# A change to a kernel

A Trainium2 kernel in Tile for eight cores. Each change is traced through the code before it is run; then its result is given, and at the end why.

## The inputs

From the reference program:

~~~python
D_MODEL = 1024
BATCH = 1
SEQ = 1024
DEPTH = 1
D_MIX = D_MODEL
D_CONV = D_MIX // 2
N_CONV_HEADS = 8
CONV_WIDTH = 31
D_POOL = D_MIX - D_CONV
POOL_WINDOWS = (2, 4, 8, 16)
N_POOL_GROUPS = len(POOL_WINDOWS)
POOL_GROUP_DIM = D_POOL // N_POOL_GROUPS
D_IN = 2 * D_CONV + D_POOL
D_FF = 2816
FFN_CONV_WIDTH = 3
EPS = 1e-6
kernel_name = "hybrid_conformer_pool_convffn_block"
_drawn_inputs = setup_float32
def setup_float32(seed: int = 0) -> dict:
    key = jax.random.key(0)
    ks = jax.random.split(key, 17)
    f32 = jnp.float32
    L = DEPTH
    def nrm(k, shape, scale):
        return jax.random.normal(k, shape, f32) * scale
    return {
        "x": jax.random.normal(ks[0], (BATCH, SEQ, D_MODEL), f32),
        "norm_mix_g": 1.0 + nrm(ks[1], (L, D_MODEL), 0.05),
        "w_in": nrm(ks[2], (L, D_MODEL, D_IN), D_MODEL ** -0.5),
        "conv_a_w": nrm(ks[3], (L, CONV_WIDTH, D_CONV), CONV_WIDTH ** -0.5),
        "conv_a_b": nrm(ks[4], (L, D_CONV), 0.02),
        "ln_a_g": 1.0 + nrm(ks[5], (L, D_CONV), 0.05),
        "ln_a_b": nrm(ks[6], (L, D_CONV), 0.02),
        "pool_w": nrm(ks[7], (L, N_POOL_GROUPS, POOL_GROUP_DIM, POOL_GROUP_DIM), POOL_GROUP_DIM ** -0.5),
        "pool_scale": 1.0 + nrm(ks[8], (L, D_POOL), 0.1),
        "w_out": nrm(ks[9], (L, D_MIX, D_MODEL), D_MIX ** -0.5),
        "norm_ffn_g": 1.0 + nrm(ks[10], (L, D_MODEL), 0.05),
        "w_up": nrm(ks[11], (L, D_MODEL, 2 * D_FF), D_MODEL ** -0.5),
        "conv_f_w": nrm(ks[12], (L, FFN_CONV_WIDTH, D_FF), FFN_CONV_WIDTH ** -0.5),
        "conv_f_b": nrm(ks[13], (L, D_FF), 0.02),
        "w_down": nrm(ks[14], (L, D_FF, D_MODEL), D_FF ** -0.5),
        "norm_final_g": 1.0 + nrm(ks[15], (D_MODEL,), 0.05),
    }
def setup_float32(seed=0):
    import zlib
    import numpy as np
    out = dict(_drawn_inputs(seed))
    spreads = {}
    factors = {'conv_a_b': 3.925, 'ln_a_b': 7.258, 'conv_f_b': 6.64}
    for name, (base, spread) in spreads.items():
        noise = np.random.default_rng([zlib.crc32(name.encode()), seed]).standard_normal(out[name].shape)
        drawn = base * np.exp(spread * noise) if base else spread * noise
        out[name] = __import__('jax').numpy.asarray(drawn.astype(out[name].dtype))
    for name, factor in factors.items():
        out[name] = (out[name] * factor).astype(out[name].dtype)
    return out
def setup_inputs():
    return {k: jnp.asarray(v).astype(jnp.bfloat16) for k, v in setup_float32(0).items()}
~~~

## The kernel

This version passes the check below. Lines that stand in the diff are not repeated here, as marked.

~~~python
import ml_dtypes
import numpy as np
from concourse import mybir, bass
from concourse.masks import make_identity
from concourse.replica_groups import get_cc_xor_peer_info
BF = mybir.dt.bfloat16
F32 = mybir.dt.float32
ACT = mybir.ActivationFunctionType
ALU = mybir.AluOpType
ET = mybir.EngineType
EPS = 1e-6
WINDOWS = (2, 4, 8, 16)
FFH = 1408
NT = 11
TABW = 2 * 288
def input_shard_spec():
    return {
        "w_down": (None, "core_a", None),
        "conv_f_w": (None, None, "core_a"),
        "conv_f_b": (None, "core_a"),
        "conv_a_w": (None, None, "hbm"),
        "conv_a_b": (None, "hbm"),
        "pool_w": (None, "hbm", None, None),
        "pool_scale": (None, "hbm"),
    }
def _table():
    t = np.zeros((8, 128, TABW), np.float32)
    for r in range(8):
        first = r < 2
        for gs in range(2):
            w = WINDOWS[2 * (r % 2) + gs]
            base = 288 * gs
            for o in range(-2, 256):
                if first and o < 0:
                    continue
                cnt = min(o + 1, w) if first else w
                for s in range(o - w + 1, o + 1):
                    if first and s < 0:
                        continue
                    v = 1.0 / cnt - (1.0 if s == o else 0.0)
                    if s < 0:
                        for j in range(4):
                            t[r, 32 * j + 32 + s, base + o + 2] = v
                    elif s < 128:
                        if o < 143:
                            t[r, s, base + 17 + o] = v
                    else:
                        t[r, s - 128, base + 160 + o - 128] = v
    return t.reshape(8 * 128, TABW).astype(ml_dtypes.bfloat16)
def _masks():
    t = np.ones((8, 128, 2), np.float32)
    t[0:2, :, 0] = 0.0
    t[0, :, 1] = 0.0
    return t.reshape(8 * 128, 2)
def kernel(tc, ins, outs):
    nc = tc.nc
    PE = nc.tensor
# ... lines 58 to 69 stand in the diff
        def peer(arm, x):
            p = get_cc_xor_peer_info(arm.logical, x, node_id_4=arm.node_id_4)
            return dict(pid=p.peer_pid, routing_id=p.peer_routing_id, dma_engine_mask=p.peer_dma_mask)
        def rows(nm):
# ... lines 74 to 79 stand in the diff
        vt1 = sb.tile([64, 128], BF, name="vt1")
        vt2 = sb.tile([62, 128], BF, name="vt2")
# ... lines 82 to 119 stand in the diff
        wv = sb.tile([128, 8, FFH], BF, name="wv")
        wd = sb.tile([128, NT, 1024], BF, name="wd", tag="wbig")
        wdd = ins["w_down"][0].rearrange("(k p) n -> p k n", p=128)
        gfin = sb.tile([128, 1024], BF, name="gfin")
# ... lines 124 to 148 stand in the diff
        V.memset(Wp[:], 0.0)
# ... lines 150 to 157 stand in the diff
        rbF = sb.tile([128, 2, 130], F32, name="rbF")
        precv = sb.tile([128, 2, 1024], BF, name="precv")
# ... lines 160 to 175 stand in the diff
                A.activation(Wp[32 * s:32 * s + 32, :, :, q0:8].rearrange("p j c q -> p j q c"),
# ... lines 177 to 303 stand in the diff
                V.tensor_copy(t[:, 0:2], pv[:, bass.ds(hv * 2 + c, 2)])
                V.tensor_copy(t[:, 2:4], pv[:, bass.ds(c + 2 - hv * 2, 2)])
            px = [bank(i, [128, 3, 130], F32, f"px{i}") for i in range(3)]
# ... lines 307 to 399 stand in the diff
            G.tensor_tensor(out=r2[:], in0=v2[:], in1=mhalf[:, 0:2], op=ALU.pow)
            dg2 = sb.tile([128, 130], F32, name="dg2")
            V.tensor_scalar(out=dg2[:, 2:130], in0=ident[:], scalar1=r2[:, 1:2], scalar2=None, op0=ALU.mult)
# ... lines 403 to 480 stand in the diff
~~~

## The check

Each version is built for the chip and then run in the instruction-level simulator with its race detector on. The run must end, and the outputs must be finite and agree with the reference within bounds. A version can fail by a data race, a semaphore race, a deadlock, NaN or inf, wrong values, a read of memory that it has not written, or a refusal by the build. The simulator fills memory that was never written with NaN and refuses most reads of bytes that still belong to an earlier tile. Tile gives a tile its slot at its first write; tiles of one tag take their slots in the order in which the code first writes them, while other ready work may be reordered; a deadlock over slots is found when the kernel is built.

## Change 1, to the kernel above

~~~diff
--- before.py
+++ after.py
@@ -58,12 +58,13 @@
     V = nc.vector
     A = nc.scalar
     G = nc.gpsimd
+    SP = nc.sync
     tab_d = nc.inline_tensor(_table(), name="postab")
     msk_d = nc.inline_tensor(_masks(), name="posmask")
     with (
         tc.tile_pool(name="sb", bufs=1) as sb,
         tc.tile_pool(name="ps", bufs=1, space=bass.MemoryType.PSUM) as ps,
-        tc.manual_schedule(engines={ET.PE}),
+        tc.manual_schedule(engines={ET.PE, ET.DVE, ET.Activation, ET.Pool, ET.SP}),
     ):
         def bank(i, shape, dt=F32, name=None):
             return ps.tile(shape, dt, tag=f"b{i}", name=name or f"bk{i}")
@@ -74,6 +75,12 @@
             return ins[nm][0].rearrange("(k p) -> k p", p=128)
         def after(dma, inst):
             tc.add_manual_dep(dma.ins, inst.ins.name, mybir.DependencyInfo(mybir.DependencyClass.Sync, mybir.DependencyReason.DATA), reason="load pacing")
+        def mm(out, lhsT, rhs, start, stop):
+            return PE.matmul(out, lhsT, rhs, start=start, stop=stop, skip_group_check=True)
+        def scaled(eng, out, in_, col):
+            if eng is A:
+                return A.activation(out, in_, ACT.Copy, scale=col)
+            return eng.tensor_scalar(out=out, in0=in_, scalar1=col, scalar2=None, op0=ALU.mult)
         ident = sb.tile([128, 128], BF, name="ident")
         make_identity(nc, ident[:])
         vt0 = sb.tile([8, 128], BF, name="vt0")
@@ -82,38 +89,38 @@
         A.dma_start(out=vt0[:], in_=rows("norm_mix_g"))
         A.dma_start(out=vt2[:], in_=ins["conv_a_w"][0].rearrange("k (c p) -> (k c) p", p=128))
         A.preload_act_table_set("silu_and_others")
-        for r0, nm, n in ((0, "norm_ffn_g", 8), (8, "conv_a_b", 2), (10, "pool_scale", 2), (12, "ln_a_g", 4), (16, "ln_a_b", 4), (20, "conv_f_b", 11)):
+        small = [(0, "norm_ffn_g", 8), (8, "conv_a_b", 2), (10, "pool_scale", 2), (12, "ln_a_g", 4), (16, "ln_a_b", 4), (20, "conv_f_b", 11)]
+        for r0, nm, n in small[:3]:
             G.dma_start(out=vt1[r0:r0 + n, :], in_=rows(nm))
-        G.dma_start(out=vt1[31:64, :], in_=ins["conv_f_w"][0].rearrange("k (c p) -> (k c) p", p=128))
-        pid = nc.sync.partition_id()
+        pid = SP.partition_id()
         xp = sb.tile([128, 2, 1024], BF, name="xp")
         xh = sb.tile([32, 1024], BF, name="xh")
-        nc.sync.dma_start(out=xp[:, 0, :], in_=ins["x"][0, bass.ds((pid // 2) * 256, 128), :])
-        nc.sync.dma_start(out=xp[:, 1, :], in_=ins["x"][0, bass.ds((pid // 2) * 256 + 128, 128), :])
-        nc.sync.dma_start(out=xh[:], in_=ins["x"][0, bass.ds((((pid // 2) + 3) % 4) * 256 + 224, 32), :])
+        SP.dma_start(out=xp[:, 0, :], in_=ins["x"][0, bass.ds((pid // 2) * 256, 128), :])
+        SP.dma_start(out=xp[:, 1, :], in_=ins["x"][0, bass.ds((pid // 2) * 256 + 128, 128), :])
+        SP.dma_start(out=xh[:], in_=ins["x"][0, bass.ds((((pid // 2) + 3) % 4) * 256 + 224, 32), :])
         tabm = sb.tile([128, 2], F32, name="tabm")
         w_in = sb.tile([128, 8, 3, 256], BF, name="w_in", tag="wbig")
         wi = ins["w_in"][0].rearrange("(k p) n -> p k n", p=128)
         hs = pid % 2
         for j, c in ((0, 512), (1, 0), (2, 1024)):
             for k in (0, 4):
-                nc.sync.dma_start(out=w_in[:, k:k + 4, j, :], in_=wi[:, k:k + 4, bass.ds(hs * 256 + c, 256)])
+                SP.dma_start(out=w_in[:, k:k + 4, j, :], in_=wi[:, k:k + 4, bass.ds(hs * 256 + c, 256)])
             if j == 0:
-                nc.sync.dma_start(out=tabm[:], in_=msk_d[bass.ds(pid * 128, 128), :])
+                SP.dma_start(out=tabm[:], in_=msk_d[bass.ds(pid * 128, 128), :])
         tab = sb.tile([128, TABW], BF, name="tab")
-        nc.sync.dma_start(out=tab[:], in_=tab_d[bass.ds(pid * 128, 128), :])
+        SP.dma_start(out=tab[:], in_=tab_d[bass.ds(pid * 128, 128), :])
         pw = sb.tile([128, 2, 128], BF, name="pw")
-        nc.sync.dma_start(out=pw[:], in_=ins["pool_w"][0].rearrange("g c d -> c g d"))
+        SP.dma_start(out=pw[:], in_=ins["pool_w"][0].rearrange("g c d -> c g d"))
+        xo = sb.tile([128, 1024], BF, name="xo")
+        xo2 = sb.tile([2, 1024], BF, name="xo2")
+        SP.dma_start(out=xo[:], in_=ins["x"][0, bass.ds(pid * 128, 128), :])
+        SP.dma_start(out=xo2[:], in_=ins["x"][0, bass.ds(((pid + 7) % 8) * 128 + 126, 2), :])
         w_out = sb.tile([128, 8, 1024], BF, name="w_out")
         wo = ins["w_out"][0].rearrange("(k p) n -> p k n", p=128)
-        nc.sync.dma_start(out=w_out[:, 4:6, :], in_=wo[:, bass.ds(hs * 2 + 4, 2), :])
-        nc.sync.dma_start(out=w_out[:, 6:8, :], in_=wo[:, bass.ds(6 - hs * 2, 2), :])
-        xo = sb.tile([128, 1024], BF, name="xo")
-        xo2 = sb.tile([2, 1024], BF, name="xo2")
-        nc.sync.dma_start(out=xo[:], in_=ins["x"][0, bass.ds(pid * 128, 128), :])
-        nc.sync.dma_start(out=xo2[:], in_=ins["x"][0, bass.ds(((pid + 7) % 8) * 128 + 126, 2), :])
-        nc.sync.dma_start(out=w_out[:, 0:2, :], in_=wo[:, bass.ds(hs * 2, 2), :])
-        nc.sync.dma_start(out=w_out[:, 2:4, :], in_=wo[:, bass.ds(2 - hs * 2, 2), :])
+        SP.dma_start(out=w_out[:, 4:6, :], in_=wo[:, bass.ds(hs * 2 + 4, 2), :])
+        SP.dma_start(out=w_out[:, 6:8, :], in_=wo[:, bass.ds(6 - hs * 2, 2), :])
+        SP.dma_start(out=w_out[:, 0:2, :], in_=wo[:, bass.ds(hs * 2, 2), :])
+        SP.dma_start(out=w_out[:, 2:4, :], in_=wo[:, bass.ds(2 - hs * 2, 2), :])
         half = pid // 4
         wu = ins["w_up"][0].rearrange("(k p) n -> p k n", p=128)
         wg = sb.tile([128, 8, FFH], BF, name="wg")
@@ -124,25 +131,22 @@
         def load_up(c0, cn, inst=None):
             s, n = c0 * 128, cn * 128
             for w, o in ((wg, 0), (wv, 2816)):
-                d = nc.sync.dma_start(out=w[:, :, s:s + n], in_=wu[:, :, bass.ds(half * FFH + (o + s), n)])
+                d = SP.dma_start(out=w[:, :, s:s + n], in_=wu[:, :, bass.ds(half * FFH + (o + s), n)])
                 if inst is not None:
                     after(d, inst)
         def load_down(c0, cn):
-            nc.sync.dma_start(out=wd[:, c0:c0 + cn, :], in_=wdd[:, c0:c0 + cn, :])
+            SP.dma_start(out=wd[:, c0:c0 + cn, :], in_=wdd[:, c0:c0 + cn, :])
         load_up(0, 2)
         hv = V.partition_id() % 2
         ha = A.partition_id() % 2
-        eye4 = sb.tile([128, 32], BF, name="eye4")
-        for s in range(4):
-            V.tensor_copy(eye4[32 * s:32 * s + 32, :], ident[32 * s:32 * s + 32, 32 * s:32 * s + 32])
+        wz = sb.tile([128, 512], BF, name="wz")
+        V.memset(wz[:], 0.0)
         o512 = sb.tile([128, 128], BF, name="o512")
         V.memset(o512[:], 1.0 / 512)
         o1024 = sb.tile([128, 1], BF, name="o1024")
         V.memset(o1024[:], 1.0 / 1024)
         onesf = sb.tile([128, 128], F32, name="onesf")
         V.memset(onesf[:], 1.0)
-        wz = sb.tile([128, 512], BF, name="wz")
-        V.memset(wz[:], 0.0)
         mhalf = sb.tile([128, 3], F32, name="mhalf")
         V.memset(mhalf[:], -0.5)
         Wp = sb.tile([128, 4, 2, 8], F32, name="Wp")
@@ -150,8 +154,10 @@
         R = sb.tile([128, 4, 2, 288], BF, name="R")
         for s in range(1, 4):
             V.memset(R[32 * s:32 * s + 32, :, :, 0:8 * s], 0.0)
+        eye4 = sb.tile([128, 32], BF, name="eye4")
+        for s in range(4):
+            V.tensor_copy(eye4[32 * s:32 * s + 32, :], ident[32 * s:32 * s + 32, 32 * s:32 * s + 32])
         x1z = sb.tile([128, 8, 2, 128], BF, name="x1z")
-        V.memset(x1z[:, :, :, 64:128], 0.0)
         yr = sb.tile([128, 4, 130], BF, name="yr")
         ysend = sb.tile([128, 4, 130], BF, name="ysend")
         h2 = sb.tile([128, 2, 8, 130], BF, name="h2")
@@ -160,16 +166,20 @@
         every = sb.tile([128, 4, 2, 1024], BF, name="every")
         psend = sb.tile([128, 2, 1024], BF, name="psend")
         ob = sb.tile([128, 2, 1024], BF, name="ob")
-        with tc.collective(replica_groups=[list(range(8))], shared_outs=[yr[:], h2[:], rbF[:], precv[:], every[:]], sems=10) as cc:
+        with tc.collective(replica_groups=[list(range(8))], shared_outs=[yr[:], h2[:], rbF[:], precv[:], every[:]], sems=11) as cc:
             def warm(b, n, name):
                 t = bank(b, [128, 512], F32, name)
                 for _ in range(n):
                     PE.matmul(t[:], wz[:, 0:128], wz[:], start=True, stop=True)
-            warm(7, 7, "warm0")
+            warm(7, 5, "warm0")
+            gmp = bank(4, [128, 8], BF, "gmp")
+            PE.transpose(gmp[:], vt0[:], ident[0:8, 0:8])
+            gm = sb.tile([128, 8], F32, name="gm")
+            V.tensor_copy(gm[:], gmp[:])
             wps = bank(3, [128, 4, 62], F32, "wps")
             for s in range(4):
                 for j in range(4):
-                    PE.matmul(wps[32 * s:32 * s + 32, j, :], vt2[:, 32 * j:32 * j + 32], ident[0:62, 0:62], start=(j == 0), stop=True, skip_group_check=True)
+                    mm(wps[32 * s:32 * s + 32, j, :], vt2[:, 32 * j:32 * j + 32], ident[0:62, 0:62], j == 0, True)
             for s in range(4):
                 q0 = 1 if s == 3 else 0
                 k0 = 23 - 8 * s + q0
@@ -177,127 +187,130 @@
                              wps[32 * s:32 * s + 32, :, 2 * k0:2 * (k0 + 8 - q0)].rearrange("p j (q c) -> p j q c", c=2), ACT.Copy, scale=0.5)
             S = sb.tile([128, 4, 16, 32], BF, name="S")
             for j in range(4):
-                G.tensor_tensor(
+                (V if j < 2 else G).tensor_tensor(
                     out=S[:, j, :, :], in0=eye4[:].unsqueeze(1).broadcast_to([128, 16, 32]),
                     in1=Wp[:, j, :, :].rearrange("p c q -> p (c q)").unsqueeze(2).broadcast_to([128, 16, 32]), op=ALU.mult)
-            gmp = bank(4, [128, 8], BF, "gmp")
-            PE.transpose(gmp[:], vt0[:], ident[0:8, 0:8])
-            gm = sb.tile([128, 8], F32, name="gm")
-            V.tensor_copy(gm[:], gmp[:])
+            warm(7, 2, "warm1")
             pt = [bank(i, [128, 3, 288], BF, f"pt{i}") for i in range(3)]
             for c0, cn, src in ((32, 128, xp[:, 0, :]), (160, 128, xp[:, 1, :]), (0, 32, xh[:])):
                 for k in range(8):
                     PE.transpose(pt[k // 3][:, k % 3, c0:c0 + cn], src[:, k * 128:k * 128 + 128], ident[0:cn, 0:cn])
-            pv = sb.tile([128, 64], F32, name="pv")
-            gf = pv[:, 0:8]
-            cab, psc = pv[:, 8:10], pv[:, 10:12]
-            cfb, cfw = pv[:, 20:31], pv[:, 31:64]
-            hT = sb.tile([128, 8, 288], BF, name="hT")
-            for k in range(8):
-                if k % 2:
-                    A.activation(hT[:, k, :], pt[k // 3][:, k % 3, :], ACT.Copy, scale=gm[:, k:k + 1])
-                else:
-                    V.tensor_scalar(out=hT[:, k, :], in0=pt[k // 3][:, k % 3, :], scalar1=gm[:, k:k + 1], scalar2=None, op0=ALU.mult)
+            warm(7, 3, "warm2")
             junk = sb.tile([128, 1024], BF, name="junk")
             junk2 = sb.tile([128, 1024], BF, name="junk2")
             ss = sb.tile([128, 3], F32, name="ss")
-            A.activation(junk[:], xp[:, 0, :], ACT.Square, accum_out=ss[:, 0:1])
-            V.scalar_tensor_tensor(out=junk2[:], in0=xp[:, 1, :], scalar=1.0, in1=xp[:, 1, :], op0=ALU.mult, op1=ALU.mult, accum_out=ss[:, 1:2])
-            A.activation(junk[0:32, :], xh[:], ACT.Square, accum_out=ss[0:32, 2:3])
+            A.activation(junk[:], xp[:, 0, :], ACT.Square, scale=1.0 / 32, accum_out=ss[:, 0:1])
+            V.scalar_tensor_tensor(out=junk2[:], in0=xp[:, 1, :], scalar=1.0 / 1024, in1=xp[:, 1, :], op0=ALU.mult, op1=ALU.mult, accum_out=ss[:, 1:2])
+            A.activation(junk[0:32, :], xh[:], ACT.Square, scale=1.0 / 32, accum_out=ss[0:32, 2:3])
             for j in range(1, 4):
-                V.tensor_copy(ss[32 * j:32 * j + 32, 2:3], ss[0:32, 2:3])
+                G.tensor_copy(ss[32 * j:32 * j + 32, 2:3], ss[0:32, 2:3])
             ms = sb.tile([128, 3], F32, name="ms")
-            V.tensor_scalar(out=ms[:], in0=ss[:], scalar1=1.0 / 1024, scalar2=EPS, op0=ALU.mult, op1=ALU.add)
+            G.tensor_scalar(out=ms[:], in0=ss[:], scalar1=EPS, scalar2=None, op0=ALU.add)
             rs = sb.tile([128, 3], F32, name="rs")
             G.tensor_tensor(out=rs[:], in0=ms[:], in1=mhalf[:], op=ALU.pow)
+            for r0, nm, n in small[3:]:
+                G.dma_start(out=vt1[r0:r0 + n, :], in_=rows(nm))
+            G.dma_start(out=vt1[31:64, :], in_=ins["conv_f_w"][0].rearrange("k (c p) -> (k c) p", p=128))
+            G.memset(x1z[:, :, :, 64:128], 0.0)
+            hT = sb.tile([128, 8, 288], BF, name="hT")
+            for k in range(8):
+                scaled(A if k % 2 else V, hT[:, k, :], pt[k // 3][:, k % 3, :], gm[:, k:k + 1])
             dgx = sb.tile([128, 288], F32, name="dgx")
             V.tensor_scalar(out=dgx[:, 32:160], in0=ident[:], scalar1=rs[:, 0:1], scalar2=None, op0=ALU.mult)
             V.tensor_scalar(out=dgx[:, 160:288], in0=ident[:], scalar1=rs[:, 1:2], scalar2=None, op0=ALU.mult)
             V.tensor_scalar(out=dgx[0:32, 0:32], in0=ident[0:32, 0:32], scalar1=rs[0:32, 2:3], scalar2=tabm[0:32, 0:1], op0=ALU.mult, op1=ALU.mult)
-            pg = [bank(4 + m, [128, 288], F32, f"ig{m}") for m in range(2)]
-            pl = [bank(6 + m, [128, 288], F32, f"iv{m}") for m in range(2)]
+            ig = [bank(4 + m, [128, 288], F32, f"ig{m}") for m in range(2)]
+            iv = [bank(6 + m, [128, 288], F32, f"iv{m}") for m in range(2)]
             for k in range(8):
                 for m in range(2):
-                    PE.matmul(pg[m][:], w_in[:, k, 0, m * 128:m * 128 + 128], hT[:, k, :], start=(k == 0), stop=(k == 7))
-            pvp = bank(2, [128, 64], BF, "pvp")
-            PE.transpose(pvp[:], vt1[:], ident[0:64, 0:64])
-            V.tensor_copy(pv[:], pvp[:])
+                    mm(ig[m][:], w_in[:, k, 0, m * 128:m * 128 + 128], hT[:, k, :], k == 0, k == 7)
             rb = bank(3, [128, 288], F32, "rb")
-            PE.matmul(rb[:, 32:288], onesf[:], dgx[:, 32:288], start=True, stop=False, skip_group_check=True)
-            PE.matmul(rb[:, 0:32], onesf[0:32, :], dgx[0:32, 0:32], start=False, stop=True, skip_group_check=True)
+            mm(rb[:, 32:288], onesf[:], dgx[:, 32:288], True, False)
+            mm(rb[:, 0:32], onesf[0:32, :], dgx[0:32, 0:32], False, True)
             rbs = sb.tile([128, 288], F32, name="rbs")
             A.copy(rbs[:], rb[:])
             for m in range(2):
                 for k in range(8):
-                    PE.matmul(pl[m][:], w_in[:, k, 1, m * 128:m * 128 + 128], hT[:, k, :], start=(k == 0), stop=(k == 7))
+                    mm(iv[m][:], w_in[:, k, 1, m * 128:m * 128 + 128], hT[:, k, :], k == 0, k == 7)
+            pvp = bank(2, [128, 64], BF, "pvp")
+            PE.transpose(pvp[:], vt1[:], ident[0:64, 0:64])
             hh = sb.tile([128, 2, 288], BF, name="hh")
             gn = sb.tile([128, 2, 288], F32, name="gn")
             vr = sb.tile([128, 2, 288], F32, name="vr")
             for m in range(2):
-                V.tensor_tensor(out=gn[:, m, :], in0=pg[m][:], in1=rbs[:], op=ALU.mult)
+                V.tensor_tensor(out=gn[:, m, :], in0=ig[m][:], in1=rbs[:], op=ALU.mult)
                 A.activation(gn[:, m, :], gn[:, m, :], ACT.Tanh, scale=0.5)
-            for m in range(2):
-                V.tensor_tensor(out=vr[:, m, :], in0=pl[m][:], in1=rbs[:], op=ALU.mult)
+            def glu(m):
+                V.tensor_tensor(out=vr[:, m, :], in0=iv[m][:], in1=rbs[:], op=ALU.mult)
                 V.scalar_tensor_tensor(out=hh[:, m, :], in0=gn[:, m, :], scalar=1.0, in1=vr[:, m, :], op0=ALU.add, op1=ALU.mult)
+            def spread(m, who):
                 for s in range(4):
                     for j in range(4):
                         o = R[32 * s:32 * s + 32, j, m, 8 * s:288]
                         i = hh[32 * j:32 * j + 32, m, 0:288 - 8 * s]
-                        e = "VAVGVAVVVAVGVAVG"[s * 4 + j]
-                        if e == "G":
-                            G.tensor_copy(o, i)
-                        elif e == "A":
+                        e = who[s * 4 + j]
+                        if e == "A":
                             A.copy(o, i)
                         else:
-                            V.tensor_copy(o, i)
-            pn = bank(0, [128, 2, 256], F32, "pn")
-            pnh = bank(1, [128, 256], F32, "pnh")
+                            (G if e == "G" else V).tensor_copy(o, i)
+            pn = [bank(0, [128, 256], F32, "pn0"), bank(1, [128, 256], F32, "pn1"), bank(4, [128, 256], F32, "pn2")]
+            xn = sb.tile([128, 3, 256], BF, name="xn")
+            glu(0)
+            spread(0, "VAVGVAVVVAVGVAVG")
             for b in range(2):
                 for k in range(8):
-                    PE.matmul(pn[:, b, :], hT[:, k, 32 + 128 * b:160 + 128 * b], w_in[:, k, 2, :], start=(b == 0 and k == 0), stop=(k == 7), skip_group_check=True)
+                    mm(pn[b][:], hT[:, k, 32 + 128 * b:160 + 128 * b], w_in[:, k, 2, :], k == 0, k == 7)
+                if b == 0:
+                    scaled(A, xn[:, 0, :], pn[0][:], rs[:, 0:1])
             for kk in range(2):
                 for j in range(4):
-                    PE.matmul(pnh[32 * j:32 * j + 32, :], hT[:, 4 * kk + j, 0:32], w_in[:, 4 * kk + j, 2, :], start=(kk == 0), stop=(kk == 1), skip_group_check=True)
-            xn = sb.tile([128, 3, 256], BF, name="xn")
-            for b in range(2):
-                A.activation(xn[:, b, :], pn[:, b, :], ACT.Copy, scale=rs[:, b:b + 1])
-            A.activation(xn[:, 2, :], pnh[:], ACT.Copy, scale=rs[:, 2:3])
-            pc = [bank(4 + i, [128, 258], F32, f"pc{i}") for i in range(2)]
+                    mm(pn[2][32 * j:32 * j + 32, :], hT[:, 4 * kk + j, 0:32], w_in[:, 4 * kk + j, 2, :], kk == 0, kk == 1)
+            glu(1)
+            spread(1, "VAVGVGVVVAVGVVVG")
+            pv = sb.tile([128, 64], F32, name="pv")
+            V.tensor_copy(pv[:], pvp[:])
+            gf = pv[:, 0:8]
+            cab, psc = pv[:, 8:10], pv[:, 10:12]
+            cfb, cfw = pv[:, 20:31], pv[:, 31:64]
+            scaled(A, xn[:, 1, :], pn[1][:], rs[:, 1:2])
+            scaled(A, xn[:, 2, :], pn[2][:], rs[:, 2:3])
+            pc = [bank(6 + i, [128, 258], F32, f"pc{i}") for i in range(2)]
             pb = [bank(2 + i, [128, 258], F32, f"pb{i}") for i in range(2)]
-            pm = [bank(6 + i, [128, 258], F32, f"pm{i}") for i in range(2)]
+            pm = [bank(4 + i, [128, 258], F32, f"pm{i}") for i in range(2)]
             dT = sb.tile([128, 2, 258], BF, name="dT")
             yo = sb.tile([128, 4, 130], BF, name="yo")
-            ct = 0
-            for ct in range(2):
+            def conv(ct):
                 for q in range(8):
                     for j in range(4):
-                        PE.matmul(pc[ct][32 * j:32 * j + 32, :], S[:, j, ct * 8 + q, :], R[:, j, ct, 23 + q:281 + q],
-                                  start=(q == 0), stop=(q == 7), skip_group_check=True)
-                if ct == 0:
-                    for g in range(2):
-                        b0 = 288 * g
-                        gc = slice(g * 128, g * 128 + 128)
-                        PE.matmul(pb[g][:, 0:17], xn[:, 2, gc], tab[:, b0:b0 + 17], start=True, stop=False, skip_group_check=True)
-                        PE.matmul(pb[g][:, 2:145], xn[:, 0, gc], tab[:, b0 + 17:b0 + 160], start=False, stop=False, skip_group_check=True)
-                        PE.matmul(pb[g][:, 130:258], xn[:, 1, gc], tab[:, b0 + 160:b0 + 288], start=False, stop=True, skip_group_check=True)
-                    V.tensor_copy(dT[:, 0, :], pb[0][:])
-                    A.copy(dT[:, 1, :], pb[1][:])
+                        mm(pc[ct][32 * j:32 * j + 32, :], S[:, j, ct * 8 + q, :], R[:, j, ct, 23 + q:281 + q], q == 0, q == 7)
+            conv(0)
             for g in range(2):
-                PE.matmul(pm[g][:], pw[:, g, :], dT[:, g, :], start=True, stop=True)
-            def windows(eng_v, reg, dst, src, ownp):
-                off = reg * 128 if ownp else 128 - reg * 128
-                return dst, src[:, bass.ds(off, 130)]
+                b0 = 288 * g
+                gc = slice(g * 128, g * 128 + 128)
+                mm(pb[g][:, 0:17], xn[:, 2, gc], tab[:, b0:b0 + 17], True, False)
+                mm(pb[g][:, 2:145], xn[:, 0, gc], tab[:, b0 + 17:b0 + 160], False, False)
+                mm(pb[g][:, 130:258], xn[:, 1, gc], tab[:, b0 + 160:b0 + 288], False, True)
             V.tensor_scalar(out=ysend[:, 0, :], in0=pc[0][:, bass.ds(128 - hv * 128, 130)], scalar1=cab[:, 0:1], scalar2=None, op0=ALU.add)
+            A.copy(dT[:, 0, :], pb[0][:])
+            V.tensor_copy(dT[:, 1, :], pb[1][:])
+            conv(1)
+            for g in range(2):
+                mm(pm[g][:], pw[:, g, :], dT[:, g, :], True, True)
             A.activation(ysend[:, 1, :], pc[1][:, bass.ds(128 - ha * 128, 130)], ACT.Identity, bias=cab[:, 1:2])
-            V.tensor_scalar(out=ysend[:, 2, :], in0=pm[0][:, bass.ds(128 - hv * 128, 130)], scalar1=psc[:, 0:1], scalar2=None, op0=ALU.mult)
-            A.activation(ysend[:, 3, :], pm[1][:, bass.ds(128 - ha * 128, 130)], ACT.Copy, scale=psc[:, 1:2])
             for arm in tc.SwitchCoreId([ET.Pool], n=128):
                 cc.remote_dma(yr[:, 0:2, :], ysend[:, 0:2, :], remote_sem=cc.sems[0], **peer(arm, 1))
+            cc.wait_inc(cc.sems[0], 16, acquire=[yr[:, 0:2, :]])
+            scaled(V, ysend[:, 2, :], pm[0][:, bass.ds(128 - hv * 128, 130)], psc[:, 0:1])
+            scaled(A, ysend[:, 3, :], pm[1][:, bass.ds(128 - ha * 128, 130)], psc[:, 1:2])
+            for arm in tc.SwitchCoreId([ET.Pool], n=128):
                 cc.remote_dma(yr[:, 2:4, :], ysend[:, 2:4, :], remote_sem=cc.sems[1], **peer(arm, 1))
+            cc.wait_inc(cc.sems[1], 16, acquire=[yr[:, 2:4, :]])
             V.tensor_scalar(out=yo[:, 0, :], in0=pc[0][:, bass.ds(hv * 128, 130)], scalar1=cab[:, 0:1], scalar2=None, op0=ALU.add)
             A.activation(yo[:, 1, :], pc[1][:, bass.ds(ha * 128, 130)], ACT.Identity, bias=cab[:, 1:2])
-            V.tensor_scalar(out=yo[:, 2, :], in0=pm[0][:, bass.ds(hv * 128, 130)], scalar1=psc[:, 0:1], scalar2=None, op0=ALU.mult)
-            A.activation(yo[:, 3, :], pm[1][:, bass.ds(ha * 128, 130)], ACT.Copy, scale=psc[:, 1:2])
+            scaled(V, yo[:, 2, :], pm[0][:, bass.ds(hv * 128, 130)], psc[:, 0:1])
+            scaled(A, yo[:, 3, :], pm[1][:, bass.ds(ha * 128, 130)], psc[:, 1:2])
+            yq = sb.tile([128, 4, 130], BF, name="yq")
+            A.activation(yq[:, 0:2, :], yo[:, 0:2, :], ACT.Square)
             lng = sb.tile([128, 4], F32, name="lng")
             lnb = sb.tile([128, 4], F32, name="lnb")
             for t, c in ((lng, 12), (lnb, 16)):
@@ -307,93 +320,82 @@
             def pxs(m):
                 return px[m // 3][:, m % 3, :]
             for m in range(8):
-                PE.matmul(pxs(m)[:, 2:130], xo[:, m * 128:m * 128 + 128], ident[:], start=(m % 3 == 0), stop=False, skip_group_check=True)
+                mm(pxs(m)[:, 2:130], xo[:, m * 128:m * 128 + 128], ident[:], m % 3 == 0, False)
             for m in range(8):
-                PE.matmul(pxs(m)[:, 0:2], xo2[:, m * 128:m * 128 + 128], ident[0:2, 0:2], start=False, stop=False, skip_group_check=True)
-            yq = sb.tile([128, 4, 130], BF, name="yq")
+                mm(pxs(m)[:, 0:2], xo2[:, m * 128:m * 128 + 128], ident[0:2, 0:2], False, False)
+            def proj(k, src, stop=False):
+                for m in range(8):
+                    mm(pxs(m), w_out[:, k, m * 128:m * 128 + 128], src, False, stop)
             st = bank(3, [128, 4], F32, "st")
             mb = bank(7, [128, 130], F32, "mb")
-            sem = cc.sems[0]
-            A.activation(yq[:, 0:2, :], yo[:, 0:2, :], ACT.Square)
-            cc.wait_inc(cc.sems[0], 16, acquire=[yr[:, 0:2, :]])
-            cc.wait_inc(cc.sems[1], 16, acquire=[yr[:, 2:4, :]])
-            got = A.activation(yq[:, 2:4, :], yr[:, 0:2, :], ACT.Square)
-            load_up(2, 2, got)
             def yc(c):
                 return yo[:, c, :] if c < 2 else yr[:, c - 2, :]
-            first = True
-            for cts in ((0, 1), (2, 3)):
-                for c in cts:
-                    PE.matmul(mb[:], o512[:], yc(c), start=(c == 0), stop=(c == 3))
+            def stats(cts, first):
                 for b, c0 in ((0, 0), (1, 2)):
                     for i in range(2):
                         for c in cts:
                             t = yq[:, c, :] if i else yc(c)
-                            PE.matmul(st[:, 2 * i + b:2 * i + b + 1], t[:, c0:c0 + 128], o512[:, 0:1], start=first, stop=(c == 3), skip_group_check=True)
+                            mm(st[:, 2 * i + b:2 * i + b + 1], t[:, c0:c0 + 128], o512[:, 0:1], first, c == 3)
                             first = False
-                if cts[0] == 0:
-                    for k in (4, 5):
-                        for m in range(8):
-                            PE.matmul(pxs(m), w_out[:, k, m * 128:m * 128 + 128], yo[:, k - 2, :], start=False, stop=False, skip_group_check=True)
+                for c in cts:
+                    mm(mb[:], o512[:], yc(c), c == 0, c == 3)
+            stats((0, 1), True)
+            proj(4, yo[:, 2, :])
+            proj(5, yo[:, 3, :])
+            got = A.activation(yq[:, 2:4, :], yr[:, 0:2, :], ACT.Square)
+            load_up(2, 3, got)
+            stats((2, 3), False)
             mu2 = sb.tile([128, 2], F32, name="mu2")
             A.activation(mu2[:], st[:, 0:2], ACT.Square)
+            mbs = sb.tile([128, 130], F32, name="mbs")
+            A.copy(mbs[:], mb[:])
             ve = sb.tile([128, 2], F32, name="ve")
             V.scalar_tensor_tensor(out=ve[:], in0=st[:, 2:4], scalar=EPS, in1=mu2[:], op0=ALU.add, op1=ALU.subtract)
             rl = sb.tile([128, 2], F32, name="rl")
             G.tensor_tensor(out=rl[:], in0=ve[:], in1=mhalf[:, 0:2], op=ALU.pow)
-            mbs = sb.tile([128, 130], F32, name="mbs")
-            A.copy(mbs[:], mb[:])
             z = sb.tile([128, 4, 130], F32, name="z")
             for c in range(4):
                 V.tensor_tensor(out=z[:, c, :], in0=yc(c), in1=mbs[:], op=ALU.subtract)
+            proj(6, yr[:, 2, :])
+            proj(7, yr[:, 3, :])
             dg = sb.tile([128, 130], F32, name="dg")
             V.tensor_scalar(out=dg[:, 2:130], in0=ident[:], scalar1=rl[:, 1:2], scalar2=None, op0=ALU.mult)
             V.tensor_scalar(out=dg[:, 0:2], in0=ident[:, 0:2], scalar1=rl[:, 0:1], scalar2=None, op0=ALU.mult)
-            for k in (6, 7):
-                for m in range(8):
-                    PE.matmul(pxs(m), w_out[:, k, m * 128:m * 128 + 128], yr[:, k - 4, :], start=False, stop=False, skip_group_check=True)
             lb = bank(4, [128, 130], F32, "lb")
-            PE.matmul(lb[:], onesf[:], dg[:], start=True, stop=True)
+            mm(lb[:], onesf[:], dg[:], True, True)
+            warm(6, 3, "warm3")
             ym = sb.tile([128, 4, 130], BF, name="ym")
             for c in range(4):
                 V.tensor_tensor(out=z[:, c, :], in0=z[:, c, :], in1=lb[:], op=ALU.mult)
                 A.activation(ym[:, c, :], z[:, c, :], ACT.Silu, bias=lnb[:, c:c + 1], scale=lng[:, c:c + 1])
-            sq = sb.tile([128, 8, 130], BF, name="sq")
-            for k in range(3):
-                for m in range(8):
-                    PE.matmul(pxs(m), w_out[:, k, m * 128:m * 128 + 128], ym[:, k, :], start=False, stop=False, skip_group_check=True)
+            for c in range(4):
+                proj(c, ym[:, c, :], c == 3)
             for m in range(8):
-                PE.matmul(pxs(m), w_out[:, 3, m * 128:m * 128 + 128], ym[:, 3, :], start=False, stop=True, skip_group_check=True)
-            for m in range(8):
-                if m % 2:
-                    A.activation(h2[:, 0, m, :], pxs(m), ACT.Copy, scale=gf[:, m:m + 1])
-                else:
-                    V.tensor_scalar(out=h2[:, 0, m, :], in0=pxs(m), scalar1=gf[:, m:m + 1], scalar2=None, op0=ALU.mult)
+                scaled(A if m % 2 else V, h2[:, 0, m, :], pxs(m), gf[:, m:m + 1])
             for arm in tc.SwitchCoreId([ET.Pool], n=128):
                 cc.remote_dma(h2[:, 1, :, :], h2[:, 0, :, :], remote_sem=cc.sems[2], **peer(arm, 4))
             cc.wait_inc(cc.sems[2], 8, acquire=[h2[:, 1, :, :]])
+            sq = sb.tile([128, 8, 130], BF, name="sq")
             for i in range(3):
                 n = min(3, 8 - 3 * i)
                 A.activation(sq[:, 3 * i:3 * i + n, :], px[i][:, 0:n, :], ACT.Square)
             aT = sb.tile([128, NT, 2, 2, 64], BF, name="aT")
+            pgs, pls = {}, {}
             def up(i, o):
-                last = None
                 for k in range(8):
-                    last = PE.matmul(pgs[i][:, o, :], wg[:, k, i * 128:i * 128 + 128], h2[:, o, k, :], start=(k == 0 and o.start == 0), stop=(k == 7), skip_group_check=True)
+                    mm(pgs[i][:, o, :], wg[:, k, i * 128:i * 128 + 128], h2[:, o, k, :], k == 0 and o.start == 0, k == 7)
                 for k in range(8):
-                    PE.matmul(pls[i][:, o, :], wv[:, k, i * 128:i * 128 + 128], h2[:, o, k, 2:130], start=(k == 0 and o.start == 0), stop=(k == 7), skip_group_check=True)
-                return last
-            pgs, pls = {}, {}
-            for i in range(2):
-                pgs[i] = bank(4 + i, [128, 2, 130], F32, f"pg{i}")
-                pls[i] = bank(6 + i, [128, 2, 128], F32, f"pl{i}")
+                    mm(pls[i][:, o, :], wv[:, k, i * 128:i * 128 + 128], h2[:, o, k, 2:130], k == 0 and o.start == 0, k == 7)
+            def up_banks(i):
+                pgs[i] = bank(4 + i % 2, [128, 2, 130], F32, f"pg{i}")
+                pls[i] = bank(6 + i % 2, [128, 2, 128], F32, f"pl{i}")
+            up_banks(0)
+            up_banks(1)
             up(0, slice(0, 1))
             st2 = bank(3, [128, 2], F32, "st2")
-            first = True
             for m in range(8):
                 for b, c0 in ((0, 0), (1, 2)):
-                    PE.matmul(st2[:, b:b + 1], sq[:, m, c0:c0 + 128], o1024[:], start=first, stop=(m == 7), skip_group_check=True)
-                    first = False
+                    mm(st2[:, b:b + 1], sq[:, m, c0:c0 + 128], o1024[:], m == 0 and b == 0, m == 7)
             v2 = sb.tile([128, 2], F32, name="v2")
             V.tensor_scalar(out=v2[:], in0=st2[:], scalar1=EPS, scalar2=None, op0=ALU.add)
             r2 = sb.tile([128, 2], F32, name="r2")
@@ -403,78 +405,110 @@
             V.tensor_scalar(out=dg2[:, 0:2], in0=ident[:, 0:2], scalar1=r2[:, 0:1], scalar2=tabm[:, 1:2], op0=ALU.mult, op1=ALU.mult)
             up(1, slice(0, 1))
             rb2 = bank(3, [128, 130], F32, "rb2")
-            PE.matmul(rb2[:], onesf[:], dg2[:], start=True, stop=True)
+            mm(rb2[:], onesf[:], dg2[:], True, True)
             A.copy(rbF[:, 0, :], rb2[:])
             for arm in tc.SwitchCoreId([ET.Pool], n=128):
-                cc.remote_dma(rbF[:, 1, :], rbF[:, 0, :], remote_sem=cc.sems[9], **peer(arm, 4))
-            cc.wait_inc(cc.sems[9], 8, acquire=[rbF[:, 1, :]])
+                cc.remote_dma(rbF[:, 1, :], rbF[:, 0, :], remote_sem=cc.sems[3], **peer(arm, 4))
+            cc.wait_inc(cc.sems[3], 8, acquire=[rbF[:, 1, :]])
             for i in range(3):
                 n = min(3, 8 - 3 * i)
                 for b in range(2):
                     A.copy(x1z[:, 3 * i:3 * i + n, b, 0:64], px[i][:, 0:n, 2 + 64 * b:66 + 64 * b])
-            for i in range(NT):
-                if i < 2:
-                    here = up(i, slice(1, 2))
-                    if i == 0:
-                        load_up(4, 2, here)
-                        load_up(6, 2)
-                        load_up(8, 3)
-                        load_down(0, 4)
-                        load_down(4, 4)
-                        load_down(8, 3)
-                        nc.sync.dma_start(out=gfin[:], in_=ins["norm_final_g"][:].partition_broadcast(128))
-                else:
-                    pgs[i] = bank(4 + i % 2, [128, 2, 130], F32, f"pg{i}")
-                    pls[i] = bank(6 + i % 2, [128, 2, 128], F32, f"pl{i}")
-                    up(i, slice(0, 2))
-                pg, pl = pgs[i], pls[i]
+            sgr = {}
+            def gate(i):
+                pv_ = pgs[i]
                 gs = sb.tile([128, 2, 130], F32, name=f"gs_{i}", tag="gs", bufs=2)
                 t0 = sb.tile([128, 2, 128], F32, name=f"t0_{i}", tag="t0", bufs=2)
                 t1 = sb.tile([128, 2, 128], F32, name=f"t1_{i}", tag="t1", bufs=2)
                 sg = sb.tile([128, 2, 128], F32, name=f"sg_{i}", tag="sg", bufs=2)
-                V.tensor_tensor(out=gs[:], in0=pg[:], in1=rbF[:], op=ALU.mult)
+                sr = sgr[i] = sb.tile([128, 2, 128], F32, name=f"sr_{i}", tag="sr", bufs=2)
+                g = V.tensor_tensor(out=gs[:], in0=pv_[:], in1=rbF[:], op=ALU.mult)
                 A.activation(t0[:], gs[:, :, 0:128], ACT.Copy, scale=cfw[:, i:i + 1])
+                if i:
+                    finish(i - 1)
                 V.scalar_tensor_tensor(out=t1[:], in0=gs[:, :, 1:129], scalar=cfw[:, 11 + i:12 + i], in1=t0[:], op0=ALU.mult, op1=ALU.add)
                 V.scalar_tensor_tensor(out=t0[:], in0=gs[:, :, 2:130], scalar=cfw[:, 22 + i:23 + i], in1=t1[:], op0=ALU.mult, op1=ALU.add)
                 A.activation(sg[:], t0[:], ACT.Silu, bias=cfb[:, i:i + 1])
-                G.tensor_tensor(out=t1[:], in0=sg[:], in1=rbF[:, :, 2:130], op=ALU.mult)
-                V.tensor_tensor(out=aT[:, i, :, :, :].rearrange("p b o t -> p o b t"), in0=t1[:].rearrange("p o (b t) -> p o b t", b=2),
-                                in1=pl[:].rearrange("p o (b t) -> p o b t", b=2), op=ALU.mult)
+                G.tensor_tensor(out=sr[:], in0=sg[:], in1=rbF[:, :, 2:130], op=ALU.mult)
+                return g
+            def finish(i):
+                V.tensor_tensor(out=aT[:, i, :, :, :].rearrange("p b o t -> p o b t"), in0=sgr[i][:].rearrange("p o (b t) -> p o b t", b=2),
+                                in1=pls[i][:].rearrange("p o (b t) -> p o b t", b=2), op=ALU.mult)
+            for i in range(NT):
+                if i < 2:
+                    up(i, slice(1, 2))
+                else:
+                    up_banks(i)
+                    up(i, slice(0, 2))
+                g = gate(i)
+                if i == 0:
+                    load_up(5, 1, g)
+                    load_up(6, 2)
+                    load_up(8, 3)
+                    load_down(0, 4)
+                    load_down(4, 4)
+                    load_down(8, 3)
+                    SP.dma_start(out=gfin[:], in_=ins["norm_final_g"][:].partition_broadcast(128))
             ov = outs[0][0].rearrange("(h r b t) d -> b r h t d", h=2, r=4, b=2)
-            for b in range(2):
-                pd = [bank(2 * b + hf, [128, 512], F32, f"pd{b}{hf}") for hf in range(2)]
-                fin = sb.tile([128, 1024], F32, name=f"fin{b}")
-                fg = sb.tile([128, 1024], F32, name=f"fg{b}", tag="fg")
-                fs = sb.tile([128, 2], F32, name=f"fs{b}")
-                for hf in range(2):
-                    c = slice(hf * 512, hf * 512 + 512)
-                    for m in range(4):
-                        PE.matmul(pd[hf][:, m * 128:m * 128 + 128], x1z[:, 4 * hf + m, b, :], ident[:], start=(m == 0), stop=False, skip_group_check=True)
-                    for k in range(NT):
-                        PE.matmul(pd[hf][:], aT[:, k, b, :, :], wd[:, k, c], start=False, stop=(k == NT - 1), skip_group_check=True)
-                    A.copy(psend[:, b, hf * 512:hf * 512 + 256], pd[hf][:, 0:256])
-                    V.tensor_copy(psend[:, b, hf * 512 + 256:hf * 512 + 512], pd[hf][:, 256:512])
-                    sem = cc.sems[3 + 2 * b + hf]
-                    for arm in tc.SwitchCoreId([ET.Pool], n=128):
-                        cc.remote_dma(precv[64:128, b, c], psend[0:64, b, c], remote_sem=sem, **peer(arm, 4))
-                        cc.remote_dma(precv[0:64, b, c], psend[64:128, b, c], remote_sem=sem, **peer(arm, 4))
-                    cc.wait_inc(sem, 16, acquire=[precv[:, b, c]])
-                    V.tensor_tensor(out=fin[:, c], in0=pd[hf][:], in1=precv[:, b, c], op=ALU.add)
-                    A.activation(junk[:, c], fin[:, c], ACT.Square, accum_out=fs[:, hf:hf + 1])
-                    V.tensor_tensor(out=fg[:, c], in0=fin[:, c], in1=gfin[:, c], op=ALU.mult)
-                fv = sb.tile([128, 1], F32, name=f"fv{b}")
-                V.tensor_tensor(out=fv[:], in0=fs[:, 0:1], in1=fs[:, 1:2], op=ALU.add)
-                V.tensor_scalar(out=fv[:], in0=fv[:], scalar1=1.0 / 1024, scalar2=EPS, op0=ALU.mult, op1=ALU.add)
-                fr = sb.tile([128, 1], F32, name=f"fr{b}")
-                G.tensor_tensor(out=fr[:], in0=fv[:], in1=mhalf[:, 0:1], op=ALU.pow)
-                A.activation(ob[:, b, 0:448], fg[:, 0:448], ACT.Copy, scale=fr[:])
-                V.tensor_scalar(out=ob[:, b, 448:1024], in0=fg[:, 448:1024], scalar1=fr[:], scalar2=None, op0=ALU.mult)
+            pieces = [(0, 0, 512), (0, 512, 512), (1, 0, 512), (1, 512, 256), (1, 768, 256)]
+            pd = {}
+            fin = [sb.tile([128, 1024], F32, name=f"fin{b}") for b in range(2)]
+            fs = sb.tile([128, 5], F32, name="fs")
+            fv = [sb.tile([128, 1], F32, name=f"fv{b}") for b in range(2)]
+            fr = [sb.tile([128, 1], F32, name=f"fr{b}") for b in range(2)]
+            def down(n):
+                b, c, w = pieces[n]
+                pd[n] = bank((0, 1, 2, 3, 4)[n], [128, w], F32, f"pd{n}")
+                for m in range(w // 128):
+                    mm(pd[n][:, m * 128:m * 128 + 128], x1z[:, c // 128 + m, b, :], ident[:], m == 0, False)
+                for k in range(NT):
+                    mm(pd[n][:], aT[:, k, b, :, :], wd[:, k, c:c + w], False, k == NT - 1)
+            def send(n):
+                b, c, w = pieces[n]
+                h = w // 2
+                A.copy(psend[:, b, c:c + h], pd[n][:, 0:h])
+                V.tensor_copy(psend[:, b, c + h:c + w], pd[n][:, h:w])
+                for arm in tc.SwitchCoreId([ET.Pool], n=128):
+                    cc.remote_dma(precv[64:128, b, c:c + w], psend[0:64, b, c:c + w], remote_sem=cc.sems[4 + n], **peer(arm, 4))
+                    cc.remote_dma(precv[0:64, b, c:c + w], psend[64:128, b, c:c + w], remote_sem=cc.sems[4 + n], **peer(arm, 4))
+                cc.wait_inc(cc.sems[4 + n], 16, acquire=[precv[:, b, c:c + w]])
+            def add(n):
+                b, c, w = pieces[n]
+                cs = slice(c, c + w)
+                V.tensor_tensor(out=fin[b][:, cs], in0=pd[n][:], in1=precv[:, b, cs], op=ALU.add)
+                A.activation(junk[:, cs], fin[b][:, cs], ACT.Square, scale=1.0 / 32, accum_out=fs[:, n:n + 1])
+                V.tensor_tensor(out=fin[b][:, cs], in0=fin[b][:, cs], in1=gfin[:, cs], op=ALU.mult)
+            def close(b):
+                G.tensor_tensor(out=fr[b][:], in0=fv[b][:], in1=mhalf[:, 0:1], op=ALU.pow)
+                A.activation(ob[:, b, 0:448], fin[b][:, 0:448], ACT.Copy, scale=fr[b][:])
+                V.tensor_scalar(out=ob[:, b, 448:1024], in0=fin[b][:, 448:1024], scalar1=fr[b][:], scalar2=None, op0=ALU.mult)
                 for arm in tc.SwitchCoreId([ET.Pool, ET.SP], n=128):
                     r = arm.logical % 8
                     if r in (1, 2, 3):
-                        cc.remote_dma(every[:, r, b, :], ob[:, b, :], remote_sem=cc.sems[7 + b], **peer(arm, r))
+                        cc.remote_dma(every[:, r, b, :], ob[:, b, :], remote_sem=cc.sems[9 + b], **peer(arm, r))
                     elif r == 0:
-                        nc.sync.dma_start(out=ov[b, 0], in_=ob[:, b, :])
-                        cc.wait_inc(cc.sems[7 + b], 48, acquire=[every[:, :, b, :]])
+                        SP.dma_start(out=ov[b, 0], in_=ob[:, b, :])
+                        cc.wait_inc(cc.sems[9 + b], 48, acquire=[every[:, :, b, :]])
                         for q in range(1, 4):
-                            nc.sync.dma_start(out=ov[b, q], in_=every[:, q, b, :])
+                            SP.dma_start(out=ov[b, q], in_=every[:, q, b, :])
+            down(0)
+            finish(NT - 1)
+            send(0)
+            down(1)
+            send(1)
+            add(0)
+            down(2)
+            add(1)
+            V.scalar_tensor_tensor(out=fv[0][:], in0=fs[:, 0:1], scalar=EPS, in1=fs[:, 1:2], op0=ALU.add, op1=ALU.add)
+            close(0)
+            send(2)
+            down(3)
+            send(3)
+            add(2)
+            down(4)
+            send(4)
+            add(3)
+            V.scalar_tensor_tensor(out=fs[:, 2:3], in0=fs[:, 2:3], scalar=EPS, in1=fs[:, 3:4], op0=ALU.add, op1=ALU.add)
+            add(4)
+            V.tensor_tensor(out=fv[1][:], in0=fs[:, 2:3], in1=fs[:, 4:5], op=ALU.add)
+            close(1)
~~~

### Trace

1. The diff in order.
 - Schedule: `manual_schedule` goes from PE alone to PE, DVE, Activation, Pool and SP. `mm` and `scaled` are wrappers.
 - Loads: the `vt1` rows are split in two groups; `xo`/`xo2` move ahead of `w_out`.
 - Constants: `wz`, `eye4` and the `x1z` memset move, the last to Pool.
 - Collective: `sems` 10→11.
 - Front: `gmp` moves earlier; the squares carry their own scale; `pn` is split over banks 0, 1 and 4; `pc` goes to 6/7 and `pm` to 4/5.
 - Exchange: the waits on `sems[0]` and `sems[1]` move up.
 - Statistics, `proj`, `load_up(2, 3, got)`, `load_up(5, 1, g)`; `rbF` uses `sems[3]`.
 - FFN: `gate(i)` with a delayed `finish(i - 1)`, and new tag `sr`, bufs=2.
 - Tail: five pieces, `pd` in banks 0–4, `sems[4 + n]`, `sems[9 + b]`, in-place `fin`.

2. Does a fixed order on every engine create a cycle in the front? Bank 4 runs `gmp`, `ig0`, `pn2`, `pm0`, `lb`, `pg0`. `gmp` is read by `V.tensor_copy(gm[:], gmp[:])`, written before the `ig` matmuls. `ig0` is read by the `gn` multiply, which precedes the `pn[2]` matmuls. `pn2` is read by `scaled(A, xn[:, 2, :], ...)` before `pm`. `pm0` is read into `ysend` and `yo` before `lb`. Bank 2 runs `pt2`, `pvp`, `pb0`, `px2`; `pvp` is read into `pv` before `conv(0)` and `pb`. Each release stands earlier in the text than the next first write, so these banks add no backward edge.

3. Do the squares still give the mean? `(x/32)^2` summed is the sum over 1024, and the DVE one multiplies by 1/1024, so `ms = ss + EPS` is right. Columns 0 and 1 are filled over 128 partitions; column 2 has rows 0–31 from ACT and the other three groups from the Pool copies. Pool reads partitions 0–31 and writes 32–127. The Trainium skill's GPSIMD page warns that consecutive Pool instructions do not order the Q7 cores, so `ms` needs a semaphore on those copies; Tile generates the waits from the recorded accesses. All operands are SBUF. Closed.

4. Are `vt1` and `x1z` written before they are read? The three late `vt1` sources and `conv_f_w` are issued on Pool before `PE.transpose(pvp[:], vt1[:], ...)` in the text; rows 0–7, 8–9, 10–11, 12–15, 16–19, 20–30 and 31–63 make 64. `x1z[..., 64:128]` is zeroed and `[..., 0:64]` copied from `px` before `down`. Closed by those lines.

5. Semaphores: indices are 0, 1, 2, 3, then 4–8 for the pieces, then 9 and 10, making 11. Waiting for `sems[0]` before the second exchange is safe because both peers send on 0 before they wait. Each piece makes two sends against a wait of 16; the removed code had the same pair, and a single peer-4 send is matched with 8. The `every` wait of 48 covers senders 1, 2 and 3. Core 0's wait in `close(0)` stands before its `send(2)`, but senders 1–3 need only pieces 0 and 1 from cores 5–7, none of which needs core 0's piece 2. No cycle there.

6. Weights: chunks 0–1, 2–4, 5, 6–7 and 8–10 cover 11. `load_up(5, 1, g)` waits for the DVE multiply of `gate(0)`, which needs only `up(0)`. `wd` shares `wbig` with `w_in`; the last `w_in` reads are the `pn` matmuls, long before. Closed. In SBUF, `fg` (4096 bytes) goes and `sr` (2 × 1024 bytes) comes, so the large change is a fall.

7. The FFN pipeline by hand.
 - i=0: `up(0, slice(1, 2))`, then `gate(0)`; `if i:` is false, so no finish. `sr_0` is written.
 - i=1: `gate(1)` calls `finish(0)`, writing `aT[:, 0]` from `sr_0` and `pl0`.
 - i=2: `up_banks(2)` takes banks 4 and 6. `pg0` was read in `gate(0)` and `pl0` in `finish(0)`, both earlier. `gate(2)` calls `finish(1)`, and `sr_2` reuses the slot of `sr_0`, whose reader is done.
 - i=5: `finish(4)` writes `aT[:, 4]`.
 - i=10, the last: `gate(10)` calls `finish(9)`. `sr_10` is written by Pool.
 After the loop `aT[:, 0]` to `aT[:, 9]` have been written; `aT[:, 10]` has not.

8. Who writes `aT[:, 10]` before its first read? The tail begins `down(0)` and then `finish(NT - 1)`. Inside `down(0)`, with piece (0, 0, 512), the loop `for k in range(NT)` reaches k=10 and issues `mm(pd[n][:], aT[:, k, b, :, :], wd[:, k, c:c + w], False, k == NT - 1)` with b=0. That reads `aT[:, 10, 0, :, :]`. The only writer of those bytes is `finish(10)`, the next statement.

9. Could dependency tracking still put the writer first? Tile takes dependencies from the access history as instructions are traced. At the traced read, the history of `aT[:, 10]` holds no write, so no read-after-write edge exists. The later `finish(10)` write meets that read as a write-after-read, so DVE must wait for the PE read. The order is therefore forced the wrong way on every schedule. It is not an unordered pair, so not a race. It is not a deadlock either: `down(0)` needs `aT` 0–9, `x1z`, `wd` and bank 0, whose `px0` readers are earlier, and nothing from `finish(10)`.

10. What do the bytes hold? `aT` is its own name in a bufs=1 pool, `sb.tile([128, NT, 2, 2, 64], ...)`, with no earlier tile of that tag and no memset. They are unwritten, filled with NaN. The last product of `pd0` would then carry NaN into `psend`, the peer, `fin` and `fs`. Pieces 1 to 4 come after `finish(NT - 1)` and read a written `aT[:, 10]`.

11. Remaining tail: `fs` columns 0 and 1 serve b=0, and 2, 3 and 4 serve b=1; EPS is added once in each. Bank 4 for `pd4` follows `pg10`, read in `gate(10)`. `pl10` sits in bank 6, untouched by the pieces. These add no further fault.

12. Forecast: the build and the front should go through. The first failure, certain on every schedule, is the k=10 matmul of `down(0)` reading `aT[:, 10, 0]` before anything has written it. NaN in the outputs would be its consequence, so the read of unwritten memory ranks ahead of NaN.

Verdict before the run: it reads memory that it has not written, or goes out of bounds (chance of passing: 3 in 100).

### Result

The version read memory that it had not written, or went out of bounds.

~~~text
concourse.bass_interp.WorkerFailure: Worker process crashed during simulation: 1 (exit code 1), 2 (exit code 1), 3 (exit code 1), 5 (exit code 1), 6 (exit code 1), 7 (exit code 1)
Worker 1 raised RuntimeError: Attempt to read data for sbuf tensor aT_1047 (id: 68) accessed memory that's uninitialized
(The other workers' errors are in this exception's `raised`, and on stderr.)
~~~

## Trying a fix

Step 8 found it. The message's `aT_1047` is the tile `aT`, and worker 1's uninitialized read matches `aT[:, 10, 0]` in `down(0)`. The repair must issue `finish(NT - 1)` first; every k then has a writer, and `down(0)` is the only early reader.

~~~diff
--- before.py
+++ after.py
@@ -492,6 +492,6 @@
                         for q in range(1, 4):
                             SP.dma_start(out=ov[b, q], in_=every[:, q, b, :])
+            finish(NT - 1)
             down(0)
-            finish(NT - 1)
             send(0)
             down(1)
~~~

With the swap, the k=10 matmul gets a read-after-write wait on the DVE product. `finish(10)` needs only `sr_10` and `pl10`, both produced earlier, so no cycle arises. The order within each engine stays the same, as do tiles, counts and space. The remaining risk is a fault in the rewritten tail that the crash hid: the five-piece exchange or the two `close` calls. Their counts and banks add up, so a pass is expected. Chance of passing: 90 in 100.

The patched version passed the check.

The run confirms that tracing `finish(NT - 1)` first removes the read, and that the tail behind it passes the check; the patched version was not run on a chip. The patch cures the fault. It gives up no part of the change: `down(0)` issues on PE and `finish` on DVE, so each engine keeps its order, and only the k=10 products of piece 0 gain a wait. No other place needs mending.

## Why change 1 failed

Tile orders accesses by the history it has traced, as its description says, so a consumer traced before its producer gets no wait on it. Before the change each trip of the loop wrote its own `aT[:, i]`, so all eleven were traced before the tail. On a chip (not run) the k=10 term of piece 0 would use whatever bytes SBUF held, so the result would be harmed too.

The trace in hindsight. Steps 7 to 9 decided it: the count of `finish` calls, the k=10 read and the dependency that points the wrong way. Two statements of step 5 and one of step 6 are false. Step 5: "Core 0's wait in `close(0)` stands before its `send(2)`" treats `cc.wait_inc` as an executed wait; by default it executes nothing, and the later accesses of `every[:, :, b, :]`, here the SP output DMAs, wait for 48. The conclusion of no cycle there stands. The same step's "Waiting for `sems[0]` before the second exchange" is false for the same reason: the declared count does not hold the second exchange; the later accesses of `yr[:, 0:2, :]` wait for it. Step 6 says that the multiply of `gate(0)` "needs only `up(0)`"; it also reads `rbF[:]`, whose half 0 comes from `A.copy(rbF[:, 0, :], rb2[:])` and whose half 1 comes from the peer on `sems[3]`. The patched version, with only the two lines exchanged, settles that the semaphore slots, bank reuse and weight pacing pass this check; it settles nothing about the chip.

To carry over. When a loop's last stage is delayed by one trip, find the leftover call after the loop and check that it is traced before the first consumer of what it writes.
